# A change to a kernel

A Trainium2 kernel in raw Bass. Each change is traced through the code before it is run; then its result is given, and at the end why.

## The inputs

From the reference program:

~~~python
D_MODEL = 1024
BATCH = 1
SEQ = 256
DEPTH = 1
PLE_DIM = 256
EPS = 1e-6
ROPE_THETA = 10000.0
MOBA_HEADS = 8
MOBA_HEAD_DIM = 64
MOBA_BLOCK = 256
MOBA_TOPK = 3
MOBA_Q_CHUNK = 16
MOBA_WIDTH = MOBA_HEADS * MOBA_HEAD_DIM
MLA_HEADS = 8
MLA_Q_LORA = 256
MLA_KV_LORA = 128
MLA_NOPE_DIM = 64
MLA_ROPE_DIM = 32
MLA_V_DIM = 64
MLA_QK_DIM = MLA_NOPE_DIM + MLA_ROPE_DIM
MLA_WIDTH = MLA_HEADS * MLA_V_DIM
MLA_Q_BLOCK = 128
N_EXPERTS = 32
TOP_K = 4
D_EXPERT = 1024
SWIGLU_LIMIT = 7.0
SWIGLU_ALPHA = 1.702
EXPERT_ROW_BLOCK = 128
IN_SPLITS = (MOBA_WIDTH, MOBA_WIDTH, MOBA_WIDTH, MLA_Q_LORA, MLA_KV_LORA, MLA_ROPE_DIM, D_MODEL, D_MODEL)
D_IN = 3 * MOBA_WIDTH + MLA_Q_LORA + MLA_KV_LORA + MLA_ROPE_DIM + 2 * D_MODEL
DEPTH_2 = 2
CONV_WIDTH = D_MODEL // 2
CONV_HEADS = 8
CONV_K = 3
POOL_WIDTH = D_MODEL // 2
POOL_WINDOWS = (2, 4, 8, 16)
POOL_GROUPS = len(POOL_WINDOWS)
POOL_GROUP_DIM = POOL_WIDTH // POOL_GROUPS
MIX_WIDTH = CONV_WIDTH + POOL_WIDTH
def setup_inputs(seed=0):
    out = dict(first_inputs(seed))
    for name, value in second_inputs(seed + 1).items():
        if name != "x":
            out[name + "_2"] = value
    return out
def setup_inputs(seed=0):
    import zlib
    import numpy as np
    out = dict(_drawn_inputs(seed))
    spreads = {}
    factors = {'moba_q_norm': 3.107,
     'moba_k_norm': 3.696,
     'mla_q_lat_norm': 6.933,
     'mla_kv_lat_norm': 4.156,
     'mla_q_norm': 2.918,
     'mla_k_norm': 4.051,
     'b_gate_up': 7.992,
     'b_down': 8.0,
     'g_ple': 39.664,
     'b_ada_2': 3.136,
     'g_post_2': 4.135}
    for name, (base, spread) in spreads.items():
        noise = np.random.default_rng([zlib.crc32(name.encode()), seed]).standard_normal(out[name].shape)
        drawn = base * np.exp(spread * noise) if base else spread * noise
        out[name] = __import__('jax').numpy.asarray(drawn.astype(out[name].dtype))
    for name, factor in factors.items():
        out[name] = (out[name] * factor).astype(out[name].dtype)
    return out
~~~

## The kernel

This version passes the check below. Parts that the changes do not touch are left out, as marked.

~~~python
import numpy as np
import concourse.bass as bass
from concourse import mybir
from contextlib import ExitStack
P = 128
S, D = 256, 1024
HALVES = S // P
KC = D // P
HEADS, HD = 8, 64
QL, KVL, ROPE, QK = 256, 128, 32, 96
NOPE, VD = 64, 64
E, TOPK, F = 32, 4, 1024
CAP = 64
ROUNDS = S // CAP
PCOLS = ROUNDS * E
# ... lines 16 to 26 left out
GROUPS = 6
BINS = 8
QUADS = E // 4
PER_QUAD = 4 * GROUPS
PAIRS = E // 2
# ... lines 32 to 51 left out
def shape_constants():
# ... lines 53 to 60 left out
    def rope(dim):
        half = dim // 2
        inv = np.float32(THETA) ** (-(np.arange(half, dtype=np.float32) / np.float32(half)))
# ... lines 64 to 69 left out
    for k in range(P):
        c[k, C_SEL + k % E:C_SEL + PCOLS:E] = 1.0
# ... lines 72 to 78 left out
def build(nc, t, out):
# ... lines 80 to 84 left out
    ds = bass.ds
    ctx = ExitStack()
    with ctx:
# ... lines 88 to 114 left out
        gains = sb("gains", [P, 2 * HD + 2 * QK + E])
# ... lines 116 to 118 left out
        wr = sb("wr", [P, KC, E])
# ... lines 120 to 132 left out
        before = const[:, C_BEFORE:C_BEFORE + P]
# ... lines 134 to 200 left out
        b_rt = gains[:, 2 * HD + 2 * QK:2 * HD + 2 * QK + E]
# ... lines 202 to 207 left out
        ada_out ada_in chunk_used1 chunk_used2 chunk_used3
# ... lines 209 to 216 left out
        ring2 = [sem(f"ring2_{i}") for i in range(BINS)]
# ... lines 218 to 263 left out
        def filled(eng, name):
            p, fills, _, chunks = U1[name]
            if chunks:
                eng.wait_ge(s["chunk_used1"], chunks)
            else:
                eng.wait_ge(full1[p], fills + 1)
            return p
        def moved(eng, name):
            eng.wait_ge(moved1[U1[name][0]], U1[name][2] + 1)
# ... lines 273 to 277 left out
        def filled3(eng, name):
            p, fills, _, chunks = U3[name]
            if chunks:
                eng.wait_ge(s["chunk_used3"], chunks)
            else:
                eng.wait_ge(full3[p], fills + 1)
            return p
        def moved3_(eng, name):
            eng.wait_ge(moved3[U3[name][0]], U3[name][2] + 1)
            return U3[name][0]
        def filledL(eng, l, name):
            p, fills, _, chunks = UL[name]
            if chunks:
                eng.wait_ge(s["chunk_used3"], l * PER_LAYER + (PRE3 + chunks))
            else:
                eng.wait_ge(fullL[p], l * LF[p] + (fills + 1))
            return p
        def movedL_(eng, l, name):
            p, _, moves, _ = UL[name]
            eng.wait_ge(movedL[p], l * LM[p] + (moves + 1 + FIRST))
            return p
        RT_BANK, POS_BANK = 2 * U1["fT0"][0], 2 * U1["fT0"][0] + 1
        def pair(p):
            return ps[:, 2 * p:2 * p + 2, :]
        def flat(p, n=1024, at=0):
            return ps[:, 2 * p:2 * p + 2, :].rearrange("p a b -> p (a b)")[:, at:at + n]
        def cols(a, i, l=None):
            return a[:, i:i + 1] if l is None else a[:, ds(l + i, 1)]
        mods_f = mods[:].rearrange("p a b -> p (a b)")
        def k_rows(w, r0, nk, c0, n):
            return w[0, r0:r0 + nk * P, c0:c0 + n].rearrange("(k p) n -> p k n", p=P)
        col_groups = [(0, 512), (512, 512), (1536, 416), (1024, 512),
                      (1952, 512), (2464, 512), (2976, 512), (3488, 512)]
        w_in_v = t["w_in"][0].rearrange("(p k) n -> p k n", k=KC)
        GROUP1 = ["q", "k", "lat", "v", "ga0", "ga1", "gb0", "gb1"]
        def chunk1(name, i):
            if name in GROUP1:
                c0, n = col_groups[GROUP1.index(name)]
                return w_in_v[:, 4 * i:4 * i + 4, c0:c0 + n], 4, n
            if name[0:3] == "ada":
                return (t["w_ada_2"][int(name[3]), i % 2 * 512:i % 2 * 512 + 512, i // 2 * 512:i // 2 * 512 + 512]
                        .rearrange("(k p) n -> p k n", p=P), 4, 512)
            g = int(name[1])
            w = {"A": t["w_branch_a"], "B": t["w_branch_b"], "o": t["w_out"]}[name[0]]
            return k_rows(w, i * 512, 4, g * 512, 512), 4, 512
        chunks1 = [chunk1(*c) for c in order1]
        N1 = len(chunks1)
        chunks3 = [(k_rows(t["w_ple_proj"], 0, 2, 0, D), 2, D)]
        for g in range(2):
            for kh in range(2):
                chunks3.append((k_rows(t["w_ple_gate"], kh * 512, 4, g * 512, 512), 4, 512))
        PRE3 = len(chunks3)
        GROUPL = [("up", 4), ("gp", 5), ("ua", 0), ("ca", 2), ("ba", 1), ("ga", 3)]
        for l in range(LAYERS):
            for _, g in GROUPL:
                for kh in range(2):
                    chunks3.append((t["w_in_2"][l, kh * 512:kh * 512 + 512, g * 512:g * 512 + 512]
                                    .rearrange("(k p) n -> p k n", p=P), 4, 512))
            for c in (4, 0):
                for g in range(2):
                    chunks3.append((t["w_out_2"][l, c * P:c * P + 512, g * 512:g * 512 + 512]
                                    .rearrange("(k p) n -> p k n", p=P), 4, 512))
        PER_LAYER = (len(chunks3) - PRE3) // LAYERS
        assert PER_LAYER % SLOTS3 == 0 and PRE3 == 5
        def slot3(n, tile=ring):
            return tile[:, n % SLOTS3, :]
        def high_of(m):
            return w_high[(m - 4 if m >= 4 else m) % HIGHS]
        def chunk_parts(m):
            return [a.rearrange("p (a b) -> p a b", a=4) for a in (high_of(m), slot3(m + 1, w_low))]
        def bin2(s):
            b = s % BINS
            return ring[:, 2 * b:2 * b + 2, :] if b < SLOTS // 2 else more_bins[b - SLOTS // 2]
        def slot1(n, a, b):
            return ring[:, n % SLOTS1, 0:a * b].rearrange("p (a b) -> p a b", a=a)
        def low1(c, tile=ring):
            n = at1[c]
            return tile[:, n % SLOTS1, 0:4 * chunks1[n][2]]
        def high1(c):
            return split1[split_at[c]][1][:, 0:4 * chunks1[at1[c]][2]]
        def parts1(c):
            return [a.rearrange("p (a b) -> p a b", a=4) for a in (high1(c), low1(c, ring_low))]
        def slot(i, a, b):
# ... lines 361 to 366 stand in the diff
            x_v = t["x"][0].rearrange("(h p) n -> p h n", p=P)
            sp.dma_start(X[:, 0, :], x_v[:, 0, :]).then_inc(s["x0_in"], 16)
            sp.dma_start(X[:, 1, :], x_v[:, 1, :]).then_inc(s["x1_in"], 16)
            rows = [(t["g_mix"].rearrange("a (k n) -> (a k) n", n=P), 0, A_MIX),
                    (t["mla_q_lat_norm"].rearrange("a (k n) -> (a k) n", n=P), 0, A_LAT),
                    (t["mla_kv_lat_norm"].rearrange("a (k n) -> (a k) n", n=P), 0, A_LAT + 2),
                    (t["g_ffn"].rearrange("a (k n) -> (a k) n", n=P), 0, A_FFN),
                    (t["g_ple"].rearrange("a (k n) -> (a k) n", n=P), 0, A_PLE),
                    (t["g_pre_2"].rearrange("a (k n) -> (a k) n", n=P), 0, A_PRE),
                    (t["g_post_2"].rearrange("a (k n) -> (a k) n", n=P), 0, A_POST),
                    (t["w_conv_2"].rearrange("l k (c n) -> (l k c) n", n=P), 0, A_CONV),
                    (t["pool_scale_2"].rearrange("l (c n) -> (l c) n", n=P), 0, A_PSC),
                    (t["b_ada_2"].rearrange("l (c n) -> (l c) n", n=P), 1, B_ADA),
                    (t["c_2"].rearrange("a (k n) -> (a k) n", n=P), 1, B_C)]
            def ada_moved(l):
                sp.wait_ge(s["ada_out"], 4 * (l + 1))
                for r in range(4):
                    for c in range(4):
                        sp.dma_start(ada_mods[l][ADA_COLS * c:ADA_COLS * c + ADA_COLS, r, :],
                                     ada_rows[l][32 * r:32 * r + ADA_COLS, c * P:c * P + P]).then_inc(s["ada_in"], 16)
            for n, (src, a, b) in enumerate(chunks1):
                if n == used1("ada0") + SLOTS1 + 1:
                    ada_moved(0)
                if n >= SLOTS1:
                    sp.wait_ge(s["chunk_used1"], n - SLOTS1 + 1)
                sp.dma_start(slot1(n, a, b), src).then_inc(ring1[n % SLOTS1], 16)
                if n == 1:
                    for row, i, r in rows:
                        sp.dma_start(vec_rows[r:r + row.shape[0], i, :], row).then_inc(s["vec_in"], 16)
                    for dst, gain in ((g_mq, t["moba_q_norm"]), (g_mk, t["moba_k_norm"]), (g_lq, t["mla_q_norm"]),
                                      (g_lk, t["mla_k_norm"]), (b_rt, t["b_router"])):
                        sp.dma_start(dst, gain[0].partition_broadcast(P)).then_inc(s["gain_in"], 16)
                if n == 3:
                    sp.dma_start(const[:, P:NCONST], t["consts"][:, P:NCONST]).then_inc(s["const_in"], 16)
                    sp.dma_start(wr[:], t["w_router"][0].rearrange("(k p) n -> p k n", p=P)).then_inc(s["wr_in"], 16)
                if n == 7:
                    sp.dma_start(wuq, t["w_uq"][0].rearrange("(k p) n -> p k n", p=P)).then_inc(s["wuq_in"], 16)
                    sp.dma_start(wukv, t["w_ukv"][0]).then_inc(s["wukv_in"], 16)
            def load(e, s):
                q, two = s % GROUPS, bin2(s)
                if q < 4:
# ... lines 408 to 419 stand in the diff
                    sp.wait_ge(s["chunk_used1"], max(of_chunks) + 1)
            sp.wait_ge(s["y_done"], 2)
            load(1, GROUPS)
            for k in (4, 0, 1, 2, 3):
                phase1_left(k)
                load(0, k)
            sp.wait_ge(s["chunk_used1"], used1("o1"))
            load(0, GROUPS - 1)
# ... lines 428 to 437 stand in the diff
                with sp.Fori(0, extra) as r:
                    with sp.Fori(0, QUADS) as i:
                        quad(i * 4, lambda k: sp.wait_ge(s["chunk_used2"], r * (E * GROUPS) + i * PER_QUAD
                                                         + (E * GROUPS + k - BINS + 1)))
            for n, (src, a, b) in enumerate(chunks3):
                if n < SLOTS3:
                    sp.wait_ge(s["chunk_used2"], extra * (E * GROUPS) + (E * GROUPS - BINS + n // 2 + 1))
                else:
                    sp.wait_ge(s["chunk_used3"], n - SLOTS3 + 1)
                sp.dma_start(slot3(n).rearrange("p (a b) -> p a b", a=a), src).then_inc(ring3[n % SLOTS3], 16)
            for h in range(HALVES):
                sp.wait_ge(s["x_ready"], 2 * LAYERS + h + 1)
                sp.dma_start(out[0, h * P:h * P + P, :], X[:, h, :]).then_inc(s["out_stored"], 16)
            sp.wait_ge(s["out_stored"], 16 * HALVES)
        @block.gpsimd
        def _(pool):
            G.memset(cwide[:], 0.0).then_inc(s["cwide_zero"], 1)
            for a in [s[n] for n in ("scatT_done", "gu_used", "sc_used", "hidT_ready")] + movedL:
                pool.sem_inc(a, FIRST)
            pool.wait_ge(s["const_in"], 16)
            def b2(a, w):
                return a.unsqueeze(1).to_broadcast([P, HALVES, w])
            def hv(a):
                return a.rearrange("p (h w) -> p h w", h=HALVES)
            def table(dst, cos, sin, g, w):
                G.tensor_tensor(hv(dst[0]), hv(cos), b2(g, w), ALU.mult)
                h = w // 2
                G.tensor_tensor(hv(dst[1])[:, :, 0:h], hv(sin)[:, :, 0:h], b2(g[:, h:w], h), ALU.mult)
                return G.tensor_tensor(hv(dst[1])[:, :, h:w], hv(sin)[:, :, h:w], b2(g[:, 0:h], h), ALU.mult)
            powers = [0]
            def power(w0, n):
                powers[0] += 1
                pool.wait_ge(s["pow_in"], powers[0])
                G.tensor_tensor(st[:, w0:w0 + n], st[:, w0:w0 + n],
                                const[:, C_MHALF:C_MHALF + 1].to_broadcast([P, n]),
                                ALU.pow).then_inc(s["pow_out"], 1)
            power(118, 2)
            pool.wait_ge(s["gain_in"], 16 * 6)
            for i, g in ((0, g_mq), (1, g_mk)):
                table(mtab[i], const[:, C_MCOS:C_MSIN], const[:, C_MSIN:C_LCOS], g, HD)
            for i, g in ((0, g_lq), (1, g_lk)):
                last = table(ltab[i], const[:, C_LCOS:C_LSIN], const[:, C_LSIN:C_SEL], g[:, NOPE:QK], ROPE)
            last.then_inc(s["tables_done"], 1)
            power(16, 16)
            power(32, 16)
            power(0, 4)
            power(16, 16)
            power(32, 16)
            moved(pool, "yTb")
            gate_up = t["b_gate_up"][0].rearrange("e (u g n) -> e u g n", u=2, g=2)
            for g in range(2):
                for r0 in (64 * g, 64 * g + E):
                    rows = raw_bias[r0:r0 + E, :]
                    pool.dma_start(rows[:, 0:1024].rearrange("p (u n) -> p u n", u=2), gate_up[:, :, g, :]
                                   ).then_inc(s["bias_in"], 16)
                    pool.dma_start(rows[:, 1024:1536], t["b_down"][0, :, g * 512:g * 512 + 512]
                                   ).then_inc(s["bias_in"], 16)
            power(0, 1)
            power(1, 1)
            pool.wait_ge(s["routed"], 1)
            pool.dma_start(pin, t["p"][0, 0].rearrange("(h p) n -> p h n", p=P)).then_inc(s["p_in"], 16)
            pool.wait_ge(s["w_highs"], 1)
            for z, n in ((U, PAD), (Z, 2), (WA, PAD), (WB, PAD)):
                G.memset(z[:, :, 0:n], 0.0).then_inc(s["pads_set"], 1)
            pool.dma_start(invw, t["inv_windows"]).then_inc(s["inv_in"], 16)
            power(0, 2)
            for h in range(HALVES):
                power(2 + h, 1)
            for l in range(LAYERS):
                pool.wait_ge(movedL[1], l * LM[1] + FIRST)
                pool.dma_start(wpool, t["w_pool_2"][l].rearrange("g c d -> c g d")).then_inc(s["wpool_in"], 16)
                for h in range(HALVES):
                    power(h, 1)
                    if l + 1 < LAYERS:
                        power(2 + h, 1)
        @block.scalar
        def _(act):
            act.dma_start(ident, t["consts"][:, 0:P]).then_inc(s["ident_in"], 16)
            act.dma_start(mix8[:], t["g_mix"][0].rearrange("(p k) -> p k", k=KC)).then_inc(s["mix_in"], 16)
            act.dma_start(gain8[:], t["g_ffn"][0].rearrange("(p k) -> p k", k=KC)).then_inc(s["gain_in"], 16)
# ... lines 518 to 523 left out
            def move(name, dst, src):
                p = filled(act, name)
                A.copy(dst, src(p)).then_inc(moved1[p], 1)
# ... lines 527 to 558 left out
            w1_high("v", 1)
            normed("lat", lat, 416)
            normed("v", moba[2])
            for name, dst in (("qTa", qTa), ("kTa", kTa)):
                move(name, dst, lambda p: flat(p).rearrange("p (a b) -> p a b", a=4))
            scaled(filled(act, "latT"), moved1, lambda i: latT[i], 3, lambda i: cols(colA, A_LAT + i))
            w1_high("ga0", 0)
            act.wait_ge(s["pow_out"], 4)
            for h in range(HALVES):
                p = filled(act, f"qm{h}")
                A.activation(qm[:, h, :], flat(p, 768), ACT.Copy, scale=st[:, h:h + 1]).then_inc(moved1[p], 1)
            w1_high("ga0", 1)
            for h in range(HALVES):
                p = filled(act, f"kv{h}")
                A.activation(kv[:, h, :], flat(p), ACT.Copy, scale=st[:, 2 + h:3 + h]).then_inc(moved1[p], 1)
            def ada_out(l):
                act.wait_ge(s["chunk_used1"], used1(f"ada{l}"))
                for r in range(0, P, 32):
                    A.copy(ada_rows[l][r:r + ADA_COLS, :], ps[r:r + ADA_COLS, ADA_BANK, :]).then_inc(s["ada_out"], 1)
            w1_high("ga1", 0)
            ada_out(0)
            for h in range(2 * HEADS):
                b, scale = h % 2, (HD if h < HEADS else QK) ** -0.5
                act.wait_ge(s["scored"], h + 1)
                c = 64 + h // HEADS * 16 + h % HEADS
                A.activation(prob[:, b, 0:P], prob[:, b, 0:P], ACT.Exp, bias=st[:, 48 + 2 * b:49 + 2 * b],
                             scale=scale, accum_out=st[:, c:c + 1])
                A.activation(prob[:, b, P:3 * P], prob[:, b, P:3 * P], ACT.Exp, bias=st[:, 49 + 2 * b:50 + 2 * b],
                             scale=scale, accum_out=st[:, c + 8:c + 9]).then_inc(s["prob_done"], 1)
                if h % 4 == 3:
                    br, g = h // HEADS, h % HEADS // 4
                    normed(f"g{'ab'[br]}{g}", gate[br][:, :, g * 512:g * 512 + 512])
                if h == 2:
                    w1_high("ga1", 1)
                if h == 6:
                    w1_high("gb0", 0)
                if h == 8:
                    act.wait_ge(s["mlak_ready"], 1)
                    w1_high("gb0", 1)
                if h == 9:
                    w1_high("gb1", 0)
                if h == 11:
                    w1_high("gb1", 1)
                if h == 13:
                    w1_high("A0", 0)
                if h == 15:
                    w1_high("B0", 0)
                if h == HEADS - 1:
                    for dst, tag in ((qTb, "qTb"), (kTb, "kTb")):
                        for j in range(2):
                            move(f"{tag}{j}", dst[0:QK, 4 * j:4 * j + 4, :],
                                 lambda p: flat(p)[0:QK].rearrange("p (a b) -> p a b", a=4))
            def column_highs(name, dst):
                A.copy(dst.rearrange("p a b -> p (a b)"), flat(filled(act, name))).then_inc(s["t1_highs"], 1)
            column_highs("yTa", yT1[0][:, 0:4, :])
            column_highs("yTb", yT1[0][:, 4:8, :])
            A.activation(gate[0], gate[0], ACT.Sigmoid).then_inc(s["gates_open"], 1)
            w1_high("A1", 0)
            A.activation(gate[1], gate[1], ACT.Sigmoid).then_inc(s["gates_open"], 1)
            act.wait_ge(s["y_done"], 2)
            w1_high("B1", 0)
            w1_high("o0", 0)
            w1_high("o0", 1)
            w1_high("o1", 0)
            w1_high("o1", 1)
            column_highs("mT0", mT1[0][:, 0:4, :])
            column_highs("mT1", mT1[0][:, 4:8, :])
            act.wait_ge(s["bias_in"], 16 * 8)
            A.copy(bias[:], raw_bias).then_inc(s["bias_high"], 1)
            for h in range(HALVES):
                act.wait_ge(s["x_half"], h + 1)
                A.activation(HN[:, h, :], X[:, h, :], ACT.Square, accum_out=st[:, h:h + 1]).then_inc(s["ffn_sums"], 1)
                p = filled(act, f"fT{h}")
                A.copy(HT[:, 0:4, h * P:h * P + P], flat(p, 512).rearrange("p (a b) -> p a b", a=4)
                       ).then_inc(s["fT_high"], 1)
                act.wait_ge(s["pow_out"], FFN_NORM + h)
                A.activation(tok_high[:, h], X[:, h, :].rearrange("p (q k) -> p k q", k=KC), ACT.Copy,
                             scale=st[:, h:h + 1]).then_inc(s["tok_highs"], 1)
                act.wait_ge(s["lg_ready"], h + 1)
                A.activation(ex[:, h, :], lg[:, h, :], ACT.Exp, bias=st[:, 4 + h:5 + h]).then_inc(s["expd"], 1)
# ... lines 639 to 645 stand in the diff
                    if e == 0:
                        act.wait_ge(s["scatT_done"], i + (1 + FIRST))
                        act.wait_ge(s["sc_ready"], i * 2 + 2)
                        A.copy(scat, ps[:, 4, :].rearrange("p (h v b) -> p h v b", h=HALVES, v=2)
                               ).then_inc(s["scat_ready"], 1)
                    act.wait_ge(s["hidT_full"], i * 2 + (e + 1))
                    A.copy(hidT, ps[:, 4, :]).then_inc(s["hidT_ready"], 1)
                    act.wait_ge(s["chunk_used2"], i * (2 * GROUPS) + (e * GROUPS + GROUPS))
                    for g in range(2):
# ... lines 655 to 660 stand in the diff
                if m >= 4:
                    act.wait_ge(s["chunk_used3"], m - 4 if m - 4 >= HIGHS else min(m - 4, 3) + 2)
                A.copy(high_of(m), slot3(n)).then_inc(s["w_highs"], 1)
            cols_moved = [0]
            def columns(j, ps_of, func, **of):
                for i in (4 * j, 4 * j + 1):
                    last = A.activation(HT[:, i, :], ps_of(i % 4), func, **{a: f(i) for a, f in of.items()})
                cols_moved[0] += 1
                last.then_inc(s["x_cols"], 1)
                act.wait_ge(s["x_cols"], cols_moved[0])
                A.copy(xT_r[0][:, 4 * j:4 * j + 2, :], HT[:, 4 * j:4 * j + 2, :]).then_inc(s["x_highs"], 1)
            act.wait_ge(s["chunk_used2"], extra * (E * GROUPS) + E * GROUPS)
            w_split(0)
            w_split(1)
            p = filled3(act, "pT")
            A.copy(pT, flat(p, 512).rearrange("p (a b) -> p a b", a=2)).then_inc(moved3[p], 1)
            for j in range(2):
                p = filled3(act, f"hT{j}")
                columns(j, lambda i: flat(p, S, i * S), ACT.Copy, scale=lambda i: cols(colA, A_PLE + i))
            for h in range(HALVES):
                A.activation(HN[:, h, :], X[:, h, :], ACT.Square, accum_out=st[:, h:h + 1]).then_inc(s["ple_sums"], 1)
            w_split(2)
            w_split(3)
            act.wait_ge(s["pow_out"], NORMS)
            for g in range(2):
                if g:
                    w_split(4)
                    w_split(5)
                p = filled3(act, f"g{g}")
                for h in range(HALVES):
                    if g:
                        act.wait_ge(s["l_tmp"], h + 1)
                    A.activation(SG[:, h * 512:h * 512 + 512], ps[:, 2 * p + h, :], ACT.Sigmoid,
                                 scale=st[:, h:h + 1]).then_inc(s["ple_sig"], 1)
            def sum_of_x(l, h):
                act.wait_ge(s["x_ready"], 2 * l + h + 1)
                if l + h:
                    act.wait_ge(s["l_sums"], 2 * l + h)
                A.activation(conv, X[:, h, :].rearrange("p (a b) -> p a b", a=4), ACT.Square,
                             accum_out=st[:, 2 + h:3 + h]).then_inc(s["l_sums"], 1)
            for h in range(HALVES):
                sum_of_x(0, h)
            for l in range(LAYERS):
                m0 = 4 + 16 * l
                for j in range(2):
                    p = filledL(act, l, f"hT{j}")
                    columns(j, lambda i: flat(p, S, i * S), ACT.Identity,
                            bias=lambda i: cols(mods_f, 24 * l + i), scale=lambda i: cols(mods_f, 24 * l + 8 + i))
                for m in range(2, 6):
                    w_split(m0 + m)
                p = filledL(act, l, "up")
                act.wait_ge(s["pads_set"], 4)
                A.copy(U[:, :, PAD:W3], flat(p).rearrange("p (a b) -> p a b", a=4)).then_inc(movedL[p], 1)
                w_split(m0 + 6)
                w_split(m0 + 7)
                p = filledL(act, l, "gp")
                A.activation(SG, flat(p), ACT.Sigmoid).then_inc(s["l_gp_sig"], 1)
                w_split(m0 + 8)
                w_split(m0 + 9)
                p = filledL(act, l, "ua")
                A.copy(UA, flat(p)).then_inc(movedL[p], 1)
                for m in range(10, 16):
                    w_split(m0 + m)
                p = filledL(act, l, "ga")
                movedL_(act, l, "gp")
                A.activation(SG, flat(p), ACT.Sigmoid).then_inc(s["l_ga_sig"], 1)
                p = filledL(act, l, "gpb")
                movedL_(act, l, "ca")
                A.copy(UA, flat(p)).then_inc(movedL[p], 1)
                if l + 1 < LAYERS:
                    w_split(m0 + 16)
                    w_split(m0 + 17)
                act.wait_ge(s["l_conv"], l + 1)
                act.wait_ge(s["l_yhalf"], l + 1)
                for h in range(HALVES):
                    for g in range(2):
                        p = filledL(act, l, f"y{g}") if h else UL[f"y{g}"][0]
                        if h:
                            act.wait_ge(s["l_ysum"], l * 4 + (g + 1))
                        A.activation(PL[:, g * 512:g * 512 + 512], ps[:, 2 * p + h, :], ACT.Square,
# ... lines 741 to 744 left out
        def _(dve):
# ... lines 746 to 777 left out
            V.tensor_tensor(wr[:], wr[:], colA[:, A_FFN:A_FFN + KC].unsqueeze(2).to_broadcast([P, KC, E]), ALU.mult
# ... lines 779 to 982 left out
            def choose(h):
                dve.wait_ge(s["rt_full"], h + 1)
                run(V.scalar_tensor_tensor(lg[:, h, :], ps[:, RT_BANK, h * E:h * E + E], st[:, h:h + 1], b_rt,
# ... lines 986 to 994 left out
                for j in range(TOPK):
                    idx = top_f[:, h, j:j + 1]
                    if j == 0:
                        ins = V.tensor_scalar(mask[:, h, :], slots[:, 0:E], idx, None, ALU.is_equal)
                    else:
                        ins = V.scalar_tensor_tensor(mask[:, h, :], slots[:, 0:E], idx, mask[:, h, :],
# ... lines 1001 to 1007 left out
            def shares(h):
# ... lines 1009 to 1015 left out
                run(V.tensor_scalar(wtok[:, h, :].rearrange("p (r e) -> p r e", e=E),
                                    em[:, h, :].unsqueeze(1).to_broadcast([P, ROUNDS, E]), st[:, 6 + h:7 + h], None,
                                    ALU.mult))
            dve.wait_ge(s["bias_high"], 1)
            for r0 in (E, 64 + E):
                part = bias[r0:r0 + E, :]
                V.tensor_tensor(part, raw_bias[r0:r0 + E, :], part.bitcast(fp32), ALU.subtract
# ... lines 1023 to 1036 left out
            pos = ps[:, POS_BANK, 0:HALVES * E].rearrange("p (a b) -> p a b", a=HALVES)
            run(V.scalar_tensor_tensor(pm, pos, 1.0, mask, ALU.add, ALU.mult))
            run(V.tensor_reduce(st[:, 8:9], ps[:, POS_BANK, 2 * E:3 * E], AX, ALU.max))
            join()
            for r in range(ROUNDS):
                run(V.tensor_scalar(posm[:, :, r * E:r * E + E], pm, -1.0 - CAP * r, None, ALU.add))
            run(V.tensor_scalar(st[:, 12:12 + ROUNDS], const[:, C_THR:C_THR + ROUNDS], st[:, 8:9], None, ALU.is_lt))
            join()
            def pick_tokens(c):
                both = [P, HALVES, 2, CAP]
                V.tensor_tensor(pick[:], slots.rearrange("p (e n) -> p e n", e=2).unsqueeze(1).to_broadcast(both),
                                posm[:, :, ds(c, 2)].unsqueeze(3).to_broadcast(both), ALU.is_equal
# ... lines 1049 to 1052 left out
            def select(n, c, swapped):
                side = const[:, C_SIDE + CAP * swapped:C_SIDE + CAP * swapped + P]
                return V.tensor_scalar(esel[:, n, :], side, const[:, ds(c, 1)], None, ALU.mult)
# ... lines 1056 to 1068 left out
            extra = dve.value_load(nextra[0:1, 0:1], min_val=0, max_val=ROUNDS - 1)
# ... lines 1070 to 1073 left out
            with dve.Fori(0, extra * PAIRS + PAIRS) as i:
# ... lines 1075 to 1080 left out
                V.tensor_tensor(pickw[:, :, 0:2, :], pick[:].bitcast(fp32),
                                wtok[:, :, ds(i * 2, 2)].unsqueeze(3).to_broadcast(once), ALU.mult)
                V.tensor_tensor(pickw[:, :, 2, :], pick[:, :, 0, :].bitcast(fp32),
                                wtok[:, :, ds(i * 2, 1)].to_broadcast([P, HALVES, CAP]), ALU.mult
# ... lines 1085 to 1089 left out
                for e in range(2):
                    n = i * 2 + e
                    dve.wait_ge(s["chunk_used2"], i * (2 * GROUPS) + (e * GROUPS + 4))
# ... lines 1093 to 1100 left out
                    if e == 0:
                        add_scattered(i * 2 + 1, 1)
                        dve.wait_ge(s["chunk_used2"], i * (2 * GROUPS) + GROUPS)
# ... lines 1104 to 1107 left out
            for h in range(HALVES):
                add_scattered(extra * E + (E + h), h)
# ... lines 1110 to 1174 left out
            for l in range(LAYERS):
# ... lines 1176 to 1201 left out
                for dst, src, g0, by in ((WA, U, 0, 1), (WB, WA, 1, 2), (WA, WB, 2, 4), (WB, WA, 3, 8)):
                    lrun(V.tensor_tensor(shifted(dst, g0, 0), shifted(src, g0, 0), shifted(src, g0, by), ALU.add))
# ... lines 1204 to 1291 left out
        def _(pe):
# ... lines 1293 to 1297 left out
            def features(p, src, n=4, w=P):
                for k in range(n):
                    for h in range(HALVES):
                        last = T.transpose(flat(p, P, k * S + h * P)[0:w], src(k, h), ident)
# ... lines 1302 to 1414 left out
            def weigh_values(h):
                c = h % HEADS * HD
                def v(half):
                    if h < HEADS:
                        return moba[2][:, half, c:c + HD]
                    return kv[:, half, (h - HEADS) * (NOPE + VD) + NOPE:(h - HEADS + 1) * (NOPE + VD)]
# ... lines 1421 to 1502 left out
            def route(h):
# ... lines 1504 to 1506 left out
                for k in range(KC):
                    last = T.matmul(ps[:, RT_BANK, h * E:h * E + E], HT[:, k, h * P:h * P + P], wr[:, k, :],
                                    start=k == 0, stop=k == KC - 1)
                last.then_inc(s["rt_full"], 1)
            def count(n, half, h):
                return T.matmul(ps[:, POS_BANK, n:n + E], half, mask[:, h, :], start=h == n == 0, stop=h == 1 or n == 0,
# ... lines 1513 to 1524 left out
            count(E, ones, 0)
            count(2 * E, ones, 0)
# ... lines 1527 to 1531 left out
            count(E, before, 1)
            count(2 * E, ones, 1).then_inc(s["pos_full"], 1)
# ... lines 1534 to 1569 left out
            extra = pe.value_load(nextra[0:1, 0:1], min_val=0, max_val=ROUNDS - 1)
            def pair_of_experts(i, s0, loaded):
                for e in range(2):
# ... lines 1573 to 1581 left out
                    for k in range(KC):
                        if k % 2 == 0:
                            two = loaded(s0 + e * GROUPS + k // 2)
                        x = xg[:, k, e * CAP:e * CAP + CAP]
                        side_by_side(0, x, lambda g: two[:, k % 2, g * 512:g * 512 + 512], 0, k == KC - 1)
                        last = side_by_side(1, x, lambda g: two[:, k % 2, F + g * 512:F + g * 512 + 512], 0, k == KC - 1)
                        if k % 2:
                            last.then_inc(s["chunk_used2"], 1)
# ... lines 1590 to 1618 left out
                    for f in range(2):
                        w = loaded(s0 + e * GROUPS + 4 + f).rearrange("p a (b n) -> p (a b) n", b=2)
# ... lines 1621 to 1623 left out
                        last.then_inc(s["chunk_used2"], 1)
            with pe.Fori(0, extra * QUADS + QUADS) as i:
                def loaded(k):
                    pe.wait_ge(ring2[k % BINS], i * (16 * PER_QUAD // BINS) + 16 * (k // BINS + 1))
                    return bin2(k)
                pair_of_experts(i * 2, 0, loaded)
                pair_of_experts(i * 2 + 1, 2 * GROUPS, loaded)
            pe.wait_ge(s["y_ready"], extra * E + (E + FIRST))
            for h in range(HALVES):
                pe.wait_ge(s["sc_used"], extra * E + (E + h + FIRST))
# ... lines 1634 to 1639 left out
            pe.wait_ge(s["sc_used"], extra * E + (E + 2 + FIRST))
# ... lines 1641 to 1666 left out
            for l in range(LAYERS):
# ... lines 1668 to 1682 left out
                def group(i):
# ... lines 1684 to 1686 left out
                    def half(c, kh, first):
# ... lines 1688 to 1692 left out
                    if i == 0:
                        for kh in range(2):
                            pe.wait_ge(s["w_lows"], m + kh + 1)
                            pe.wait_ge(s["x_lows"], 4 * l + 4 + 2 * kh + 2)
                            for c in range(4):
                                half(c, kh, c % 2 == 0)
                    else:
                        pe.wait_ge(s["w_lows"], m + 2)
                        for c in range(4):
                            half(c, 0, True)
                            half(c, 1, False)
# ... lines 1704 to 1762 left out
~~~

## The check

Each version is built for the chip and then run in the instruction-level simulator with its race detector on. The run must end, and the outputs must be finite and agree with the reference within bounds. A version can fail by a data race, a semaphore race, a deadlock, NaN or inf, wrong values, a read of memory that it has not written, or a refusal by the build. The simulator fills memory that was never written with NaN and refuses most reads of bytes that still belong to an earlier tile.

## Change 1, to the kernel above

~~~diff
--- before.py
+++ after.py
@@ -361,6 +361,9 @@
             return ring[:, i % SLOTS, 0:a * b].rearrange("p (a b) -> p a b", a=a)
         gu_v = t["w_gate_up"].rearrange("a e (p q k) n -> (a e) q p k n", q=4, k=2)
         dn_v = t["w_down"].rearrange("a e (f p j) n -> (a e) f p j n", f=2, j=4)
+        def load_down(eng, e, s):
+            src = dn_v[ds(e, 1), s % GROUPS - 4].rearrange("e p j n -> (e p) j n")
+            eng.dma_start(bin2(s).rearrange("p a (b n) -> p (a b) n", b=2), src).then_inc(ring2[s % BINS], 16)
         block = ctx.enter_context(nc.Block())
         @block.sync
         def _(sp):
@@ -408,12 +411,12 @@
                     src = gu_v[ds(e, 1), q].rearrange("e p k n -> (e p) k n")
                     sp.dma_start(two, src).then_inc(ring2[s % BINS], 16)
                 else:
-                    src = dn_v[ds(e, 1), q - 4].rearrange("e p j n -> (e p) j n")
-                    sp.dma_start(two.rearrange("p a (b n) -> p (a b) n", b=2), src).then_inc(ring2[s % BINS], 16)
-            def quad(e, used):
+                    load_down(sp, e, s)
+            def quad(e, used, kinds=GROUPS):
                 for s in range(PER_QUAD):
-                    used(s)
-                    load(e + s // GROUPS, s)
+                    if s % GROUPS < kinds:
+                        used(s)
+                        load(e + s // GROUPS, s)
             def phase1_left(q):
                 of_chunks = [n for n in range(N1) if n % SLOTS1 // 2 == q]
                 if of_chunks:
@@ -428,10 +431,11 @@
             load(1, BINS - 1)
             ada_moved(1)
             for k in range(BINS, PER_QUAD):
-                sp.wait_ge(s["chunk_used2"], k - BINS + 1)
-                load(k // GROUPS, k)
+                if k % GROUPS < 4:
+                    sp.wait_ge(s["chunk_used2"], k - BINS + 1)
+                    load(k // GROUPS, k)
             with sp.Fori(0, QUADS - 1) as i:
-                quad(i * 4 + 4, lambda k: sp.wait_ge(s["chunk_used2"], i * PER_QUAD + (PER_QUAD + k - BINS + 1)))
+                quad(i * 4 + 4, lambda k: sp.wait_ge(s["chunk_used2"], i * PER_QUAD + (PER_QUAD + k - BINS + 1)), 4)
             sp.wait_ge(s["routed"], 1)
             extra = sp.value_load(nextra[0:1, 0:1], min_val=0, max_val=ROUNDS - 1)
             with sp.If(extra > 0):
@@ -639,7 +643,7 @@
             ada_out(1)
             act.wait_ge(s["routed"], 1)
             extra = act.value_load(nextra[0:1, 0:1], min_val=0, max_val=ROUNDS - 1)
-            with act.Fori(0, extra * PAIRS + PAIRS) as i:
+            def pair_of_experts(i, loads):
                 for e in range(2):
                     act.wait_ge(s["g_ready"], i * 2 + (e + 1))
                     A.activation(sig, glu, ACT.Sigmoid, scale=ALPHA).then_inc(s["sig_ready"], 1)
@@ -655,6 +659,20 @@
                         at = 64 * (g ^ e)
                         last = A.copy(yslot[g][at:at + CAP, :], ps[at:at + CAP, 5, :])
                     last.then_inc(s["y_ready"], 1)
+                    loads(e)
+            def four_experts(i, expert, n):
+                for half in range(2):
+                    def loads(e):
+                        k = 2 * half + e + 1
+                        if k <= n:
+                            for q in (4, 5):
+                                load_down(act, expert + k, k * GROUPS + q)
+                    pair_of_experts(i * 2 + half, loads)
+            with act.Fori(0, QUADS - 1) as i:
+                four_experts(i, i * 4, 4)
+            four_experts(QUADS - 1, E - 4, 3)
+            with act.Fori(0, extra * PAIRS) as i:
+                pair_of_experts(i + PAIRS, lambda e: None)
             def w_split(m):
                 n = m + 1
                 act.wait_ge(ring3[n % SLOTS3], 16 * (n // SLOTS3 + 1))
~~~

### Trace

1. Diff in order.
   - Hunk 1 adds `load_down(eng, e, s)`: a DMA from `dn_v` into `bin2(s)`, +16 on `ring2[s % BINS]`, from the engine passed in.
   - Hunk 2 makes SP's `load` call it, and gives `quad` a `kinds` filter on `s % GROUPS`.
   - Hunk 3 skips chunks with `k % GROUPS` of 4 or 5 in SP's prologue, and passes 4 as `kinds` for quads 1 to 7.
   - Hunk 4 turns ACT's expert loop into `pair_of_experts(i, loads)`.
   - Hunk 5 calls `loads(e)` after the y copies. It runs 7 looped quads, one unrolled quad, then `act.Fori(0, extra * PAIRS)`.

2. Address and shape of `load_down`. The old SP line used `dn_v[ds(e, 1), q - 4]` with `q = s % GROUPS`; the new one uses `s % GROUPS - 4`, the same number. The destination was `two = bin2(s)` rearranged with `b=2`, and still is. On ACT, s = k*6+q with k from 1 to 4, giving 10, 11, 16, 17, 22, 23, 28, 29. The modulo 6 values are 4 and 5, so the half is 0 or 1. A plain DMA without cast issued from ACT is hardware-generated, as on SP, according to the Trainium skill's "DMA: Bandwidth & Descriptors". `ds` receives ints or `i*4 + k`, at most 6*4+4 = 28 in the loop and 31 in the unrolled part, within E = 32. The operands are legal.

3. Is each of the 192 base chunks loaded exactly once?
   - Expert 0: SP keeps `load(0, k)` for 4, 0, 1, 2, 3 and `load(0, GROUPS - 1)`, so its downs 4 and 5 come from SP.
   - Expert 1: chunks 6 and 7 are SP's `load(1, ...)`.
   - The SP prologue from 8 to 23 keeps 8, 9, 12–15 and 18–21. The missing 10, 11, 16, 17, 22, 23 are ACT's in quad 0 for k = 1, 2, 3.
   - Quad 0, k = 4: expert 4, s = 28 and 29, bins 4 and 5. PE reads expert 4 as next-quad chunks 4 and 5, bins 4 and 5; 24 is a multiple of 8, so they agree.
   - Middle trip i = 3: experts 13, 14, 15, 16. Last loop trip i = 6: 25 to 28. The unrolled call with n = 3: 29, 30, 31, and k = 4 is refused by `if k <= n`.
   - SP's seven quads cover kinds 0–3 of experts 4 to 31.
   No expert is missing or doubled. The extra rounds use the default `kinds=GROUPS`, so SP loads all six kinds there, while ACT's lambda loads nothing.

4. May ACT overwrite a bin still being read? ACT issues expert n+1's downs, global chunks 6n+10 and 6n+11, over chunks 6n+2 and 6n+3. Just before the y copies it ran `act.wait_ge(s["chunk_used2"], i * (2 * GROUPS) + (e * GROUPS + GROUPS))`, which is 6(n+1). With n = 0: chunks 10 and 11 into bins 2 and 3 after the count reaches 6, while chunks 2 and 3 need only 3 and 4. With n = 15: the wait is 96, chunks 100 and 101 over 92 and 93, and 94 is needed. With n = 30: 186, for chunks 190 and 191 over 182 and 183. The increments sit on the last matmul of each chunk, and the Trainium skill's "TensorE: Matmul & The Clock Gate" states that matmuls complete in program order. The old contents are therefore consumed.

5. Can two queues adding to one `ring2` confuse a PE wait? Take bin 4: chunk 4 (SP), 12 (SP), 20 (SP), 28 (ACT), 36 (SP). PE waits 16, 32, 48, then 48+16 = 64 and 48+32 = 80. Chunk 28 is issued after count 24, which includes chunk 20's use and hence PE's wait for 48. Chunk 36, s = 12 of quad 1, is issued by SP at 24+12-8+1 = 29, meaning chunk 28 used and 64 already seen by PE. One DMA at most is outstanding per bin, so the skill's warning about two in-flight DMAs sharing a semaphore does not apply. The cross-queue order passes through PE in both directions.

6. Do the waits form a cycle? PE needs chunks 6n+10 and 6n+11 for expert n+1, so ACT must finish expert n. ACT's printed waits there are `g_ready`, `scatT_done`, `sc_ready`, `hidT_full` and `chunk_used2` at 6n+6; the last needs expert n's downs, issued one expert earlier by ACT, or by SP for n = 0. `scatT_done` is waited before `hidT_ready` of the same expert, so in the passing order it already precedes that expert's downs. SP, skipping downs, never needs ACT ahead of PE: chunk 36 waits for 28 to be used, which waits for ACT after expert 3. No cycle appears. PE lines 1573–1581 and 1590–1618 are left out, but the ACT work that gates the new DMA is the work it did before.

7. Are ACT's own counters continuous across the three calls? In the loop the pair index is i*2+half, 0 to 13; unrolled it is 14 and 15; extra is i+16. `hidT_full` then waits for 1, 2, ..., 32, then 33 onward; `chunk_used2` is 12*16+6 = 198 for the first extra expert. The old loop gave the same sequence. The odd expert's e = 1 keeps `64 * (g ^ e)`.

8. Does the handover to extra rounds or to `chunks3` lose a guard? The extra quad's chunk 4 waits 192+4-8+1 = 189, i.e. chunk 188, an ACT load, has been used. `chunks3` begins after counts from `extra`*192+185, again after use. SP's dropped waits belonged to dropped loads, and every remaining load has its own wait.

9. What does `act.Fori(0, extra * PAIRS)` do when `extra` is 0? SP puts its own `sp.Fori(0, extra)` inside `sp.If(extra > 0)`; ACT has no such guard. If the loop entered once regardless, ACT would wait for `g_ready` 33, which never comes. The value of `extra` depends on data, and the Trainium skill does not say how the loop tests its bound. An ordinary zero-trip loop skips it; no printed line shows otherwise. This remains a residual risk, not a found fault.

10. Weighing: the partition of loads, the bin reuse, the semaphore counts and the continuation of counters all close. The riskiest new access is ACT's write of bins 2 and 3 for chunks 10 and 11 (and its successors), closed by `act.wait_ge(s["chunk_used2"], i * (2 * GROUPS) + (e * GROUPS + GROUPS))`. The unguarded empty loop is the remaining doubt and would show as a hang. The forecast is a pass.

Verdict before the run: it passes the check (chance of passing: 80 in 100).

### Result

The version deadlocked.

~~~text
DeadlockException: Deadlock detected!
simulate(): machine quiescent with 22 timeline(s) still parked — deadlock:
  core 0 I-1201: parked on SemWait { wait: SyncWait { sync_type: semaphore, id: 172, ant_name: Some("g_ready"), wait_mode: sem_ge_reg, wait_value: None, wait_reg: Some("Activation_tmp_1198") }, receive_overhead_ns: 8 }
  core 0 I-2018: parked on SemWait { wait: SyncWait { sync_type: semaphore, id: 199, ant_name: Some("w_highs"), wait_mode: sem_ge_imm, wait_value: Some(1), wait_reg: None }, receive_overhead_ns: 7 }
  core 0 I-4037: parked on SemWait { wait: SyncWait { sync_type: semaphore, id: 244, ant_name: Some("moved3_2"), wait_mode: sem_ge_imm, wait_value: Some(1), wait_reg: None }, receive_overhead_ns: 12 }
[cut]
~~~

## Trying a fix

Step 9 found it. The `g_ready` wait takes its value from `Activation_tmp_1198`, so ACT is inside a loop. The wait on `moved3_2`, which ACT raises only afterwards, places it likely in `act.Fori(0, extra * PAIRS)`. The repair needs SP's guard, `If(extra > 0)`. The message is cut.

~~~diff
--- before.py
+++ after.py
@@ -672,6 +672,7 @@
                 four_experts(i, i * 4, 4)
             four_experts(QUADS - 1, E - 4, 3)
-            with act.Fori(0, extra * PAIRS) as i:
-                pair_of_experts(i + PAIRS, lambda e: None)
+            with act.If(extra > 0):
+                with act.Fori(0, extra * PAIRS) as i:
+                    pair_of_experts(i + PAIRS, lambda e: None)
             def w_split(m):
                 n = m + 1
~~~

With `extra` at 0, ACT now skips the extra pairs and reaches `w_split(0)`, which raises `w_highs`, and the `pT` copy. With `extra` above 0, the pair indices and counts are unchanged. The 32 base experts and ACT's down loads stay as they are. The remaining risks are a second fault in the phase that the deadlock hid and a race report on bins shared by the two queues, whose reuse the `chunk_used2` waits order. A pass is likely. Chance of passing: 87 in 100.

The patched version passed the check.

The pass confirms that the guard cures the deadlock and that the base experts run with ACT's loads; it was not run on a chip. Only `extra` at 0 ran, so the extra pairs stay untested. The patch gives up no part of the change, and no other printed loop needs it. "which ACT raises only afterwards" guesses at left-out lines: no printed line assigns `moved3_2` to the `pT` copy.

## Why change 1 failed

The rule is that this `Fori` must not be given a zero count: it enters its body all the same. It follows from the message and the two runs: the patch adds only `If(extra > 0)`, which changes nothing unless `extra` is 0. Before the change ACT's loop ran over `extra * PAIRS + PAIRS`, at least one trip. A chip executing the same entered body would likely hang as well, because the wait has no later increment; not run.

The trace in hindsight. Step 9 found the exact place and then dismissed it: "An ordinary zero-trip loop skips it; no printed line shows otherwise." The printed code pointed the other way: SP's `sp.Fori(0, extra)` stands inside `sp.If(extra > 0)`, a guard that is needless if a zero count skips the body. The other printed loops bounded by `extra` add a base count, such as `extra * QUADS + QUADS`. The step even worked out the failing wait, so step 10 should have ranked it as the likely first failure.

Step 6's "No cycle appears" holds for the base experts but says nothing about the added trip.

Step 8 has a false detail: chunk 188 is 31 * 6 + 2, a kind-2 chunk loaded by SP, not "an ACT load". Its guard still holds. The bin and `ring2` counts of steps 3 to 5 recount correctly.

To carry over. When a change gives a runtime loop a count that can be 0, for example by splitting off its fixed trips, check whether the loop form skips its body at 0. A guard such as `If(extra > 0)` around the same form elsewhere in the kernel is evidence that it does not.
